# A change to a kernel

A Trainium2 kernel in raw Bass. Each change is traced through the code before it is run; then its result is given, and at the end why.

## The inputs

From the reference program:

~~~python
D_MODEL = 1024
BATCH = 1
SEQ = 256
DEPTH = 2
N_MIXERS = 4
D_FF = 2816
MEM_LEN = 256
X_HEADS = 4
X_HEAD_DIM = 128
X_WIDTH = X_HEADS * X_HEAD_DIM
POOL_WINDOWS = (2, 4, 8, 16)
POOL_GROUPS = len(POOL_WINDOWS)
POOL_GROUP_DIM = D_MODEL // POOL_GROUPS
DIFF_HEAD_DIM = 64
DIFF_HEADS = D_MODEL // (2 * DIFF_HEAD_DIM)
DIFF_QK = DIFF_HEADS * 2 * DIFF_HEAD_DIM
DIFF_V = DIFF_HEADS * 2 * DIFF_HEAD_DIM
Q_BLOCK = 128
MLSTM_HEADS = 4
MLSTM_HEAD_DIM = D_MODEL // MLSTM_HEADS
MLSTM_CONV = 4
MLSTM_CHUNK = 64
GLA_HEADS = 4
GLA_KEY_DIM = D_MODEL // 2 // GLA_HEADS
GLA_VALUE_DIM = D_MODEL // GLA_HEADS
GLA_GATE_RANK = 16
GLA_TAU = 16.0
GLA_CHUNK = 64
NORM_EPS = 1e-6
SUBLN_EPS = 1e-5
POOL_IN = D_MODEL + X_WIDTH
DIFF_IN = 2 * DIFF_QK + DIFF_V + X_WIDTH
MLSTM_IN = 4 * D_MODEL + 2 * MLSTM_HEADS + X_WIDTH
GLA_IN = 2 * GLA_HEADS * GLA_KEY_DIM + 2 * D_MODEL + GLA_GATE_RANK + X_WIDTH
MIX_OUT = D_MODEL + X_WIDTH
DEPTH_2 = 1
N_MEM = 256
NEG_INF = -1e30
def setup_inputs(seed=0):
    out = dict(first_inputs(seed))
    for name, value in second_inputs(seed + 1).items():
        if name != "x":
            out[name + "_2"] = value
    return out
def setup_inputs(seed=0):
    import zlib
    import numpy as np
    out = dict(_drawn_inputs(seed))
    spreads = {}
    factors = {'mem_norm_g': 5.274, 'diff_norm_g': 3.784}
    for name, (base, spread) in spreads.items():
        noise = np.random.default_rng([zlib.crc32(name.encode()), seed]).standard_normal(out[name].shape)
        drawn = base * np.exp(spread * noise) if base else spread * noise
        out[name] = __import__('jax').numpy.asarray(drawn.astype(out[name].dtype))
    for name, factor in factors.items():
        out[name] = (out[name] * factor).astype(out[name].dtype)
    return out
~~~

## The kernel

This version passes the check below. Parts that the changes do not touch are left out, as marked.

~~~python
import math
from contextlib import ExitStack
import numpy as np
import concourse.bass as bass
from concourse import mybir
F32 = mybir.dt.float32
F32R = mybir.dt.float32r
ALU = mybir.AluOpType
ACT = mybir.ActivationFunctionType
AX = mybir.AxisListType
P = 128
D = 1024
S = 256
KT = D // P
D_FF = 2816
MID_TILES = D_FF // P
CHUNK = 2048
POOL_WINDOWS = (2, 4, 8, 16)
RAW = 3
RING = 3
COLS = CHUNK // KT
PAIRS = MID_TILES // 2
MEM_TILE = 0
# ... lines 24 to 46 left out
        at, width = TABLES[name]
# ... lines 48 to 59 left out
        half = rot // 2
        perm = np.zeros((P, P))
        cos, sin = np.ones((P, S)), np.zeros((P, S))
        for base in (0, 64):
# ... lines 64 to 87 left out
class Plan:
# ... lines 89 to 91 left out
        self.bank_reader = []
        self.values = 0
        self.c = self.e = self.read = self.m = self.y = self.j = self.u = self.aux = 0
        self.acts = 0
# ... lines 96 to 110 left out
        self.mem = 0
# ... lines 112 to 118 left out
    def chunk(self, kind, source, amid=None, **k):
        self.chunks.append(source)
        item = dict(k, kind=kind, c=self.c, opened=amid is not None)
        if amid:
            self.add("open", chunk=item)
            amid()
        self.items.append(item)
        self.c += 1
        return item
# ... lines 128 to 149 left out
        for half in range(2):
# ... lines 151 to 162 left out
        it = self.add("prep", gain=gain, resid=resid, first=self.acts, acts_free=self.acts_users,
                      x_new=self.x_new, y=self.y, y_chunk=self.y_chunk, x_turned=self.x_turned, n=self.stat,
                      double=double, wait=wait)
# ... lines 166 to 187 left out
    def down(self, source_name, idx, pairs, mid=None):
# ... lines 189 to 201 left out
    def up(self, source, p):
        for k_half in range(2):
            self.chunk("up", (*source, "gate_up", (p, k_half)), k_half=k_half, e=self.e, m=self.m + p, of="x",
                       acts=self.acts, free=self.bank_free(2), early_half=self.early_half)
# ... lines 206 to 214 left out
        self.early_half = False
        self.used("x")
        for t in range(2):
            self.bank_reader.append(("mid_done", 2 * (self.m + p) + t + 1))
# ... lines 219 to 229 stand in the diff
                          last=(p == PAIRS - 1), mid=m, j=self.acc_j, acc_taken=self.acc_taken, turn=None,
                          moved=m + 1 if p == PAIRS - 2 else None)
        return item
    def ffn(self, up, down, idx, between=()):
# ... lines 234 to 239 left out
                between.pop(0)()
        for p in range(PAIRS - 2, PAIRS):
            self.last_down = self.ffn_down((down, idx), p)
        self.m += PAIRS
# ... lines 244 to 253 stand in the diff
                       of=of, acts=self.acts if of == "x" else self.mem, free=self.bank_free(2))
            self.used(of)
            if between and k_half == 0:
                between()
        if dest == "rg":
            for t in range(2):
                self.bank_reader.append(("gated", t + 1))
            self.e += 2
        else:
            for _ in range(2):
                self.values += 1
                self.bank_reader.append(("values_read", self.values))
            self.e += 2
    def ticks(self, groups):
# ... lines 268 to 271 left out
        while todo or weighed or to_turn or to_show or put_out:
# ... lines 273 to 280 left out
            to_weigh, turned = [], None
# ... lines 282 to 371 left out
        self.base = pl.hn
# ... lines 373 to 416 left out
    def downs(slot, name, idx, pairs, between=None):
        for n, _ in enumerate(pl.down(name, idx, pairs, slot)):
# ... lines 419 to 439 left out
    slot = slots(ticks)
# ... lines 441 to 470 left out
    for _ in down:
# ... lines 472 to 484 left out
    slot = slots(ticks, norms)
    def query(pair, mid=slot):
        pl.project(w, pair * COLS, "q", 2 * pair, mid=mid,
                   factors=[2.0 ** (h + 1) * 64 ** -0.5 for h in (2 * pair, 2 * pair + 1)])
    def key(pair, mid=slot):
# ... lines 490 to 537 left out
    slot = slots(ticks, norms)
    def roped_slot(dest, at, which, read, units=()):
# ... lines 540 to 589 left out
    slot = slots(ticks)
# ... lines 591 to 613 left out
def lay_out_chunk(inputs, source, out):
    name, idx, how, at = source
# ... lines 616 to 620 left out
    elif how == "half":
        k_half, col = at
        v = w.reshape(2, 4, P, -1)[k_half][:, :, col:col + 512]
        out.reshape(P, 4, 512)[...] = v.transpose(1, 0, 2)
    elif how == "cols":
        v = w.reshape(KT, P, -1)[:, :, at:at + COLS].transpose(1, 0, 2)
        out.reshape(P, KT, COLS)[...] = v
# ... lines 628 to 632 left out
        out.reshape(P, 2, D)[...] = v
    else:
        out.reshape(P, 8, COLS)[...] = w.reshape(8, P, COLS).transpose(1, 0, 2)
def build(nc, A, plan):
    items = plan.items
    N = plan.c
    assert len(plan.chunks) == N
    with ExitStack() as ctx:
        def sb(name, shape, dt=F32):
            return ctx.enter_context(nc.sbuf_tensor(name, shape, dt))
        def sem(name):
            return ctx.enter_context(nc.semaphore(name))
        raw = sb("raw", [P, RAW, CHUNK])
# ... lines 646 to 655 stand in the diff
        obuf = sb("obuf", [P, KT, S])
        sq = sb("sq", [P, KT, S])
        four = sb("four", [P, 4, 512])
        masked = sb("masked", [P, 2, 384])
        grow = sb("grow", [P, D])
        rb = sb("rb", [P, 2, S])
        stats = sb("stats", [P, 22])
        head_stats = sb("head_stats", [P, 4, 10])
        small = sb("small", [P, 3, 8])
        lam = sb("lam", [P, 12])
        vecs = sb("vecs", [P, N_VECS])
        both_g = sb("both_g", [P, KT])
# ... lines 668 to 675 left out
        PAD = 16
        padded = work[:, 0:KT * (S + PAD)].rearrange("p (k t) -> p k t", t=S + PAD)
        shifted = [work[:, 2176 + 544 * n:2176 + 544 * (n + 1)].rearrange("p (k t) -> p k t", t=S + PAD)
                   for n in range(2)]
        dests = {"q": q_t, "k": k_t, "xq": obuf[:, 4:8], "mem_k": mem_k[:]}
# ... lines 681 to 683 left out
        mem_base = {"mem": MEM_TILE, "mem2": 4}
# ... lines 685 to 700 left out
        rb_of = {"x": rb[:, 0], "mem": rb[:, 1]}
# ... lines 702 to 714 left out
        prod_bank = [ctx.enter_context(nc.psum_tensor(f"prod{b}", [P, 512], F32)) for b in range(2)]
        aux = ctx.enter_context(nc.psum_tensor("aux", [P, 512], F32))
        o_bank = ctx.enter_context(nc.psum_tensor("o_bank", [P, 2, S], F32))
        acc = [b[:] for b in acc_bank]
        prod_flat = [b[:] for b in prod_bank]
        prod = [b[:].rearrange("p (a b) -> p a b", a=2) for b in prod_bank]
        score = acc[0:2]
        def turned_tokens(t, kt):
            bank = (acc[t], acc[t + 2], aux[:], o_bank[:].rearrange("p a b -> p (a b)"))[kt // 2]
# ... lines 724 to 735 left out
        mem_loaded = sem("mem_loaded")
        mem_tok_loaded = sem("mem_tok_loaded")
        gain_row_loaded = sem("gain_row_loaded")
        hi_done = sem("hi_done")
# ... lines 740 to 745 stand in the diff
        silu_done = sem("silu_done")
        mid_done = sem("mid_done")
        blocks_turned = sem("blocks_turned")
        early_blocks_moved = sem("early_blocks_moved")
# ... lines 750 to 758 left out
        acts_lo = sem("acts_lo")
        mem_hi = sem("mem_hi")
        mem_lo = sem("mem_lo")
# ... lines 762 to 767 left out
        rb_done = sem("rb_done")
# ... lines 769 to 774 left out
        turned = sem("turned")
        turned_read = sem("turned_read")
        o_done = sem("o_done")
# ... lines 778 to 786 left out
        lam_part = sem("lam_part")
        dve_step = sem("dve_step")
        stored = sem("stored")
# ... lines 790 to 796 stand in the diff
            return score[j % 2]
        def turned_at(unit):
            return aux[:] if unit["late"] else acc[2]
        def output_at(unit):
            if unit["out_tiles"] == 2 or unit["half"] == 0:
                return o_bank[:].rearrange("p a b -> p (a b)")
# ... lines 803 to 808 stand in the diff
        def up_bank(it, t):
            return acc[2 + t] if it["c"] in (2, 3) else prod_flat[(it["e"] + t) % 2]
        moved = mid_moved_to.rearrange("p (a t n j) -> p n t a j", a=4, t=2, n=2)
        def mid_parts(m):
            tile = mid_tile(m)
            return [mix[:, tile:tile + 2] for mix in (mix_h, mix_l)]
# ... lines 815 to 828 left out
        def bcast(ap, n):
            return ap.unsqueeze(1).broadcast_to([P, n, S])
        @block.sync
        def _(sp):
# ... lines 833 to 844 left out
            for c in range(RAW, N + RAW):
                if c < N:
                    sp.wait_ge(lo_done, c - RAW + 1)
# ... lines 848 to 854 left out
            for n, b in enumerate(BY_TOKENS):
                t, cols = piece(b)
# ... lines 857 to 860 left out
        def _(pool):
# ... lines 862 to 887 left out
            for it in items:
# ... lines 889 to 907 left out
                elif kind == "load_mem2":
                    pool.wait_ge(chunk_used, it["c"])
                    pool.dma_start(mem_tok, A["mem2"]).then_inc(mem_tok_loaded, 16)
# ... lines 911 to 927 left out
        def _(pe):
            seen = {"x": 0, "mem": 0, "mem2": 0}
            pending, late_half = [], []
            def piece_ready(c, k):
                if k < 3:
                    pe.wait_ge(piece_lo, 3 * c + k + 1)
                else:
                    pe.wait_ge(lo_done, c + 1)
            def column_passes(out, slot, a, moving_hi, moving_lo, first, last):
                wh, wl = w_hi[:, slot, a:a + P], w_lo[:, slot, a:a + P]
                pe.matmul(out, wh, moving_hi, start=first, stop=False, skip_group_check=True)
                pe.matmul(out, wh, moving_lo, start=False, stop=False, skip_group_check=True)
                return pe.matmul(out, wl, moving_hi, start=False, stop=last, skip_group_check=True)
            def token_passes(out, slot, a, still_hi, still_lo, first, last, early=None):
                wh, wl = w_hi[:, slot, a:a + 512], w_lo[:, slot, a:a + 512]
                pe.matmul(out, still_hi, wh, start=first, stop=False, skip_group_check=True)
                pe.matmul(out, still_hi, wl, start=False, stop=False, skip_group_check=True)
                if early:
                    pe.wait_ge(early_lo, early)
# ... lines 947 to 954 stand in the diff
                    bank = acc[2 * h + j]
                    for i in range(2):
                        kt = 4 * h + 2 * j + i
                        for t in range(2):
                            mm = pe.transpose(bank[:, i * S + t * P:i * S + (t + 1) * P],
                                              x[:, t, kt * P:(kt + 1) * P], ident)
                    mm.then_inc(x_turned, 1)
            def turn_tokens(it, t):
                pe.wait_ge(x_new, it["x_new"] + 2 * t + 2)
                reader(pe, it["aux_reader"])
                reader(pe, it["o_free"])
                for n in range(4):
                    for i in range(2):
                        kt = 2 * n + i
                        mm = pe.transpose(turned_tokens(t, kt), x[:, t, kt * P:(kt + 1) * P], ident)
                    mm.then_inc(x_turned, 1)
            def turn_pending():
                while pending:
                    it, half = pending.pop(0)
                    if it["kind"] == "prep_halves":
                        turn_tokens(it, half)
                    else:
                        turn_half(it, half)
            def turn_mid(it):
                pe.wait_ge(mid_done, 2 * it["m"] + 2)
                reader(pe, it["aux_reader"])
                for n in range(2):
                    for t in range(2):
                        mm = pe.transpose(aux[:, n * S + t * P:n * S + (t + 1) * P],
# ... lines 984 to 1007 stand in the diff
                        reader(pe, it["free"][t])
                    for k in range(4):
                        kt = 4 * k_half + k
# ... lines 1011 to 1014 left out
                        elif seen[of] < it["acts"] and (t == 0 or it.get("early_half")):
                            pe.wait_ge(lo_done_of, it["acts"] - KT + kt + 1)
                        if it["c"] in (1, 2) and t == 0:
                            piece_ready(it["c"], k)
                        mm = token_passes(up_bank(it, t), slot, k * 512, hi[:, base + kt, tokens(t)],
# ... lines 1020 to 1022 left out
                    if t == 0:
                        if k_half:
                            mm.then_inc(half_done, 1)
                        if not it.get("early_half"):
                            turn_pending()
                if 1 in parts:
                    if k_half:
                        seen[of] = it["acts"]
                    mm.then_inc(chunk_used, 1)
# ... lines 1032 to 1036 left out
            def down_chunk(it, parts):
                slot = it["c"] % RING
                order = BY_TOKENS if it.get("by_tokens") else range(4)
                for n, b in [(n, order[n]) for part in parts for n in (2 * part, 2 * part + 1)]:
# ... lines 1041 to 1043 left out
                    if b == 2 and it["c"] == 6:
                        pe.wait_ge(mid_done, 4)
                    for i, (high, low) in enumerate(down_tiles(it)):
                        mm = token_passes(acc[b], slot, i * D + 512 * (b // 2), high[:, tokens(t)], low[:, tokens(t)],
                                          it["first"] and i == 0, it["last"] and i == 1)
                    if it["last"] and n < 3:
                        mm.then_inc(acc_done, 1)
                    if n == 3:
                        mm.then_inc(chunk_used, 1)
# ... lines 1053 to 1062 left out
            def group_chunk(it):
                pe.wait_ge(acts_lo, it["acts"])
                for g in range(4):
                    if g < 2:
                        reader(pe, it["free"][g])
                    elif g == 2:
                        reader(pe, it["aux_reader"])
                    for half in range(2):
                        for n in range(2):
                            mm = column_passes(group_bank(it, g)[:, half], it["c"] % RING,
                                               (2 * g + n) * COLS + half * P, acts_h[:, 2 * g + n],
                                               acts_l[:, 2 * g + n], n == 0, n == 1)
                    mm.then_inc(group_done if g < 3 else chunk_used, 1)
                seen["x"] = it["acts"]
# ... lines 1077 to 1083 stand in the diff
                        if "mid" in it:
                            pe.wait_ge(mid_lo, it["mid"] + 1)
                        else:
                            pe.wait_ge(mixed, it["mixed"])
                        if it["first"]:
                            free_accumulators(it)
                if it["kind"] == "cols":
                    columns_chunk(it, parts)
                elif it["kind"] == "group":
                    group_chunk(it)
                elif it["kind"] == "down":
                    down_chunk(it, parts)
                else:
                    tokens_chunk(it, parts)
            def scores(it):
                for unit, comp, j in it["S"]:
                    pe.wait_ge(prod_read, unit["need"])
# ... lines 1101 to 1109 left out
                for t in range(2):
                    for unit, comp, j in it["S"]:
# ... lines 1112 to 1114 left out
                        bank = score_at(j)
                        if unit["table"] == "decay":
                            at, width = ((0, 256), (256, 128))[t]
                            mm = pe.matmul(bank[:, at:at + width], dests[k][r0:r1, kt, t * P:(t + 1) * P],
                                           dests[q][r0:r1, qt, S - width:S], start=True, stop=True)
                        else:
                            at, width = unit["shape"][t]
                            for n in range(unit["tiles"]):
                                mm = pe.matmul(bank[:, at:at + width], dests[q][r0:r1, qt + n, t * P:(t + 1) * P],
# ... lines 1124 to 1127 left out
            def turn_weights(it):
                unit, j = it["T"]
                pe.wait_ge(weights_done, unit["t"])
                bank = turned_at(unit)
# ... lines 1132 to 1138 left out
                for m in range(2):
                    for t, (at, width) in enumerate(unit["shape"]):
                        if m * P < width:
                            mm = pe.transpose(bank[:, out:out + P], p_slots[j % 3][:, at + m * P:at + (m + 1) * P],
# ... lines 1143 to 1201 left out
            for it in items:
# ... lines 1203 to 1230 left out
                elif kind == "spread":
                    pe.wait_ge(rstd_done, it["stat"])
                    reader(pe, it["aux_reader"])
                    for t in range(2):
                        mm = pe.matmul(aux[:, t * P:(t + 1) * P], rstd[it["slot"]][:, t:t + 1].broadcast_to([P, P]),
                                       ident, start=True, stop=True)
                    mm.then_inc(aux_done, 1)
                elif kind == "tick":
                    tick(it)
                elif kind == "rope" and it["which"] == "ret":
                    pe.wait_ge(prod_read, it["read"])
# ... lines 1242 to 1245 left out
                elif kind == "head_turn":
                    pe.wait_ge(hn_scaled, it["scaled"])
                    reader(pe, it["aux_reader"])
                    for h in range(2):
                        for t in range(2):
                            mm = pe.transpose(aux[:, h * S + t * P:h * S + (t + 1) * P], hn_on[:, h, t], ident)
                    mm.then_inc(aux_done, 1)
        @block.scalar
        def _(act):
            state = {"split": 0, "target": RING}
            def split(c):
                act.wait_ge(raw_loaded[c % RAW], 16 * (c // RAW))
                if c >= RING:
                    act.wait_ge(chunk_used, c - RING + 1)
                act.copy(w_hi[:, c % RING], raw[:, c % RAW]).then_inc(hi_done, 1)
# ... lines 1261 to 1265 left out
            def square(source, b, n, fresh=None):
                fresh = b == 0 if fresh is None else fresh
                t, cols = piece(b)
                if fresh and n >= 2:
# ... lines 1270 to 1275 stand in the diff
                for n in range(2):
                    ins = act.copy(in_blocks(mid_parts(m)[0][:, n]), moved[:, n])
                ins.then_inc(mid_hi, 1)
            def acts_pair(it, bank):
                act.wait_ge(x_turned, it["x_turned"] + bank + 1)
                for i in range(2):
                    kt = 2 * bank + i
                    act.activation(acts_h[:, kt], acc[bank][:, i * S:(i + 1) * S], ACT.Copy,
                                   scale=gain_col(it["gain"], kt)).then_inc(acts_hi, 1)
            def split_piece(c, k):
                act.wait_ge(piece_loaded[c][k], 16)
                act.copy(w_hi[:, c, quarter(k)], raw[:, c, quarter(k)]).then_inc(hi_done if k == 3 else piece_hi, 1)
            act.wait_ge(ready, 1)
            act.activation(mem_v[:, 1, 0:1], mem_v[:, 0, 0:1], ACT.Silu)
            act.wait_ge(vecs_loaded, 16)
            for it in items:
# ... lines 1292 to 1297 stand in the diff
                    if kind == "down" and it.get("moved") is not None:
                        act.wait_ge(chunk_used, it["c"])
                        moved_high(it["moved"])
                    if kind == "rows_half" and it["k_half"] and it["dest"] == "rg":
                        act.wait_ge(rstd_done, it["stat"])
                        for t in range(2):
                            if t:
                                act.wait_ge(chunk_used, it["c"] + 1)
                            else:
                                act.wait_ge(half_done, it["half"])
                            act.activation(rg[:, t], prod_flat[(it["e"] + t) % 2], ACT.Silu,
                                           scale=rstd["x"][:, t:t + 1]).then_inc(gated, 1)
                    elif kind == "rows_half" and it["k_half"]:
                        act.wait_ge(rstd_done, it["stat"])
                        r = rstd["x" if it["of"] == "x" else "mem"]
                        for t in range(2):
                            if t:
                                act.wait_ge(chunk_used, it["c"] + 1)
                            else:
                                act.wait_ge(half_done, it["half"])
                            act.activation(tok_dests[it["dest"]][:, t, it["at"]:it["at"] + 512],
                                           prod_flat[(it["e"] + t) % 2], ACT.Copy,
                                           scale=r[:, t:t + 1]).then_inc(values_read, 1)
                    elif kind == "up" and it["k_half"]:
# ... lines 1322 to 1324 left out
                        for t in range(2):
                            if t:
                                act.wait_ge(chunk_used, it["c"] + 1)
                            else:
                                act.wait_ge(half_done, it["half"])
                            m = it["m"]
                            if m:
                                act.wait_ge(mid_done, 2 * m + t - 1)
                            act.activation(gate_s[:, t], up_bank(it, t)[:, 0:S], ACT.Silu,
# ... lines 1334 to 1339 stand in the diff
                                act.wait_ge(group_done, g + 1)
                            else:
                                act.wait_ge(chunk_used, it["c"] + 1)
                            for half in range(2):
                                act.activation(mix_h[:, 2 * g + half], group_bank(it, g)[:, half], ACT.Copy,
                                               scale=gain_col("pool_scale", 2 * g + half)).then_inc(mix_hi, 1)
                    state["target"] = it["c"] + 1 + RING
                elif kind == "turn_mid":
                    act.wait_ge(aux_done, it["aux"] + 1)
                    act.copy(mid_parts(it["m"])[0].rearrange("p a b -> p (a b)"), aux[:]).then_inc(mid_hi, 1)
                elif kind == "first_prep":
                    for kt in range(KT):
# ... lines 1352 to 1359 left out
                    for b in range(4):
                        t, cols = piece(b)
                        ins = square(x[:, t, cols], b, 0)
                    ins.then_inc(squared, 1)
                elif kind == "prep":
                    flush(state["target"] - 1)
                    act.wait_ge(chunk_used, it["acts_free"])
                    act.wait_ge(acts_lo, it["first"])
                    for b in (0, 1):
                        act.wait_ge(x_new, it["x_new"] + b + 1)
                        t, cols = piece(b)
# ... lines 1371 to 1373 left out
                    for b in (2, 3):
                        act.wait_ge(x_new, it["x_new"] + b + 1)
                        t, cols = piece(b)
                        ins = square(x[:, t, cols], b, it["n"])
                        if b == 2 and it["resid"] != "post":
                            flush()
                    ins.then_inc(squared, 1)
                    acts_pair(it, 2)
                    acts_pair(it, 3)
                elif kind == "second_squares":
                    for b in range(4):
                        act.wait_ge(xf_done, b + 1)
                        t, cols = piece(b)
                        ins = square(x[:, t, cols], b, it["n"])
# ... lines 1388 to 1425 left out
                    for kt, tile in zip(it["kts"], it["tiles"]):
                        act.activation(mix_h[:, tile], mem_sources[it["source"]][:, kt], ACT.Copy,
                                       scale=gain_col(it["gain"], kt)).then_inc(mem_hi, 1)
# ... lines 1429 to 1481 left out
        def _(dve):
# ... lines 1483 to 1503 left out
            def lo_pair(it, bank):
                dve.wait_ge(acts_hi, it["first"] + 2 * bank + 2)
                for i in range(2):
                    kt = 2 * bank + i
                    dve.scalar_tensor_tensor(out=acts_l[:, kt], in0=acc[bank][:, i * S:(i + 1) * S],
                                             scalar=gain_col(it["gain"], kt), in1=acts_h[:, kt].bitcast(F32),
                                             op0=ALU.mult, op1=ALU.subtract).then_inc(acts_lo, 1)
            def moved_low(m):
                high, low = mid_parts(m)
                dve.wait_ge(mid_hi, m + 1)
                for n in range(2):
                    ins = dve.tensor_tensor(in_blocks(low[:, n]), moved[:, n], in_blocks(high[:, n].bitcast(F32)),
                                            ALU.subtract)
                ins.then_inc(mid_lo, 1)
            def add_piece(it, b):
                t, cols = piece(b)
                if it["resid"] == "post":
                    dve.scalar_tensor_tensor(out=x[:, t, cols], in0=ybuf[:, t, cols], scalar=rstd["y"][:, t:t + 1],
                                             in1=x[:, t, cols], op0=ALU.mult, op1=ALU.add).then_inc(x_new, 1)
# ... lines 1523 to 1525 left out
                else:
                    dve.wait_ge(chunk_used, it["y_chunk"])
                dve.scalar_tensor_tensor(out=x[:, t, cols], in0=acc[b], scalar=it["resid"], in1=x[:, t, cols],
                                         op0=ALU.mult, op1=ALU.add).then_inc(x_new, 1)
            def scaled_output(it, n):
                b = BY_TOKENS[n]
                t, cols = piece(b)
                dve.wait_ge(y_squared, it["y_copied"] + n + 1)
                dve.tensor_tensor(ybuf[:, t, cols], acc[b], grow[:, cols], ALU.mult).then_inc(y_copied, 1)
            def add_half(it, t):
                dve.wait_ge(rstd_done, it["n"] - 1 + t)
                dve.wait_ge(y_copied, it["y_copied"] + 2 * t + 2)
                for b in (t, t + 2):
                    cols = piece(b)[1]
                    dve.scalar_tensor_tensor(out=x[:, t, cols], in0=ybuf[:, t, cols], scalar=rstd["y"][:, t:t + 1],
                                             in1=x[:, t, cols], op0=ALU.mult, op1=ALU.add).then_inc(x_new, 1)
            def lo_half(it, t, hi_done_of, first, lo_done_of):
                for kt in range(KT):
                    if kt % 2 == 0:
                        dve.wait_ge(hi_done_of, first + kt + 2)
                    dve.scalar_tensor_tensor(out=acts_l[:, kt, tokens(t)], in0=turned_tokens(t, kt),
# ... lines 1547 to 1552 stand in the diff
                    dve.wait_ge(score_done, unit["scored"][comp])
                    reader(dve, unit["slot_free"])
                    dve.tensor_tensor(p[:, 0:S + P], score_at(j)[:, 0:S + P],
                                      table("decay")[:, unit["head"] * 384:(unit["head"] + 1) * 384],
                                      ALU.mult).then_inc(decayed, 1)
                elif unit["out"] != "norm":
                    dve.wait_ge(exp_done, unit["max_n"][comp])
                    own(dve.reciprocal(small[:, j % 3, 6:8], small[:, j % 3, 4:6]))
                    for t, (at, width) in enumerate(unit["shape"]):
                        ins = dve.tensor_scalar(p[:, at:at + width], p[:, at:at + width], small[:, j % 3, 6 + t:7 + t],
                                                None, ALU.mult)
                    ins.then_inc(weights_done, 1)
                elif comp:
# ... lines 1566 to 1573 left out
                    for t, (at, width) in enumerate(unit["shape"]):
                        ins = dve.scalar_tensor_tensor(
                            out=p[:, at:at + width], in0=p[:, at:at + width], scalar=small[:, j % 3, 2 + t:3 + t],
                            in1=p_slots[(j - 1) % 3][:, at:at + width], op0=ALU.mult, op1=ALU.add)
                    ins.then_inc(weights_done, 1)
            def tick(it):
                for unit, comp, j in it["F"]:
                    weights(unit, comp, j)
                for unit in it["L"]:
                    dve.wait_ge(o_hi, unit["o_hi"])
                    for n in range(unit["out_tiles"]):
                        dve.tensor_tensor(mix_l[:, unit["tile"] + n], output_at(unit)[:, n * S:(n + 1) * S],
                                          mix_h[:, unit["tile"] + n].bitcast(F32), ALU.subtract).then_inc(mixed, 1)
                for unit, comp, j in it["S"]:
# ... lines 1588 to 1594 left out
                    else:
                        for t, (at, width) in enumerate(unit["shape"]):
                            ins = dve.tensor_tensor_reduce(
# ... lines 1598 to 1600 left out
                        ins.then_inc(max_done, 1)
            dve.wait_ge(vecs_loaded, 16)
            own(dve.tensor_tensor(both_g[:], vecs[:, GAIN["final_norm_g"]:GAIN["final_norm_g"] + KT],
                                  vecs[:, GAIN["g_pre_mix"]:GAIN["g_pre_mix"] + KT], ALU.mult))
            for it in items:
# ... lines 1606 to 1611 stand in the diff
                        flush(state["target"] - 1 if kind == "down" and it["turn"] else None)
                    c = it["c"]
                    if kind == "down" and it.get("moved") is not None:
                        moved_low(it["moved"])
                    if kind == "up" and it["k_half"]:
# ... lines 1617 to 1620 left out
                        for t in range(2):
                            dve.wait_ge(silu_done, 2 * m + t + 1)
                            if it["turned"] and t == 0:
                                dve.wait_ge(aux_done, it["turned"])
# ... lines 1625 to 1628 left out
                            dve.scalar_tensor_tensor(out=out, in0=up, scalar=rstd["x"][:, t:t + 1], in1=gate,
                                                     op0=ALU.mult, op1=ALU.mult).then_inc(mid_done, 1)
                        if m in plan.moves:
                            dve.wait_ge(mid_done, 2 * m + 2)
                            dve.transpose(mid_blocks, four[:, 1, :]).then_inc(blocks_turned, 1)
# ... lines 1634 to 1656 stand in the diff
                                tile = 2 * g + half
                                dve.wait_ge(mix_hi, it["mix_hi"] + 2 * g + 2)
                                dve.scalar_tensor_tensor(
                                    out=mix_l[:, tile], in0=group_bank(it, g)[:, half],
                                    scalar=gain_col("pool_scale", tile), in1=mix_h[:, tile].bitcast(F32),
                                    op0=ALU.mult, op1=ALU.subtract).then_inc(mixed, 1)
                    state["target"] = c + 1 + RING
                elif kind == "turn_mid":
                    high, low = [part.rearrange("p a b -> p (a b)") for part in mid_parts(it["m"])]
                    dve.wait_ge(mid_hi, it["m"] + 1)
                    dve.tensor_tensor(low, aux[:], high.bitcast(F32), ALU.subtract).then_inc(mid_lo, 1)
                elif kind == "first_prep":
                    for kt in range(KT):
                        dve.wait_ge(acts_hi, kt + 1)
                        dve.scalar_tensor_tensor(out=acts_l[:, kt], in0=q_t[:, kt], scalar=gain_col(it["gain"], kt),
                                                 in1=acts_h[:, kt].bitcast(F32), op0=ALU.mult, op1=ALU.subtract
                                                 ).then_inc(acts_lo, 1)
# ... lines 1674 to 1693 left out
                elif kind == "second_squares":
                    dve.wait_ge(gain_row_loaded, 16)
                    dve.wait_ge(x_turned, it["x_turned"])
                    for b in range(4):
                        t, cols = piece(b)
# ... lines 1699 to 1720 left out
                    for n, (kt, tile) in enumerate(zip(it["kts"], it["tiles"])):
                        dve.wait_ge(mem_hi, it["first"] + n + 1)
                        dve.scalar_tensor_tensor(out=mix_l[:, tile], in0=mem_sources[it["source"]][:, kt],
                                                 scalar=gain_col(it["gain"], kt), in1=mix_h[:, tile].bitcast(F32),
                                                 op0=ALU.mult, op1=ALU.subtract).then_inc(mem_lo, 1)
# ... lines 1726 to 1831 left out
    for it in plan.items:
        kind = it["kind"]
# ... lines 1834 to 1923 left out
        if kind in ("up", "rows_half"):
# ... lines 1925 to 1934 left out
        if kind in ("cols", "rows_half", "group", "up"):
# ... lines 1936 to 1944 left out
    for n, source in enumerate(plan.chunks):
# ... lines 1946 to 1948 left out
    gains.update(mem_norm_g=inputs["mem_norm_g"], pool_scale=inputs["pool_scale"][0],
                 final_norm_g=inputs["final_norm_g"])
# ... lines 1951 to 1968 left out
~~~

## The check

Each version is built for the chip and then run in the instruction-level simulator with its race detector on. The run must end, and the outputs must be finite and agree with the reference within bounds. A version can fail by a data race, a semaphore race, a deadlock, NaN or inf, wrong values, a read of memory that it has not written, or a refusal by the build. The simulator fills memory that was never written with NaN and refuses most reads of bytes that still belong to an earlier tile.

## Change 1, to the kernel above

~~~diff
--- before.py
+++ after.py
@@ -219,11 +219,6 @@
         self.e += 2
     def bank_free(self, n):
         return [self.bank_reader[e - 2] if e >= 2 else None for e in range(self.e, self.e + n)]
-    def to_read(self, n):
-        for _ in range(n):
-            self.read += 1
-            self.bank_reader.append(("prod_read", self.read))
-        self.e += n
     def ffn_down(self, source, p):
         m = self.m + p
         item = self.chunk("down", (*source, "block_rows" if by_blocks(m) else "rows", p), first=(p == 0),
@@ -244,10 +239,14 @@
         self.y += 3
         self.y_chunk = self.c
     def project(self, source, col, dest, at, of="x", mid=None, factors=None):
-        self.chunk("cols", (*source, "cols", col), mid, dest=dest, at=at, of=of, e=self.e, factors=factors,
-                   acts=self.acts if of == "x" else self.mem, free=self.bank_free(1))
+        assert self.e % 2 == 0
+        self.chunk("cols", (*source, "cols", col), mid, dest=dest, at=at, of=of, n=self.read, factors=factors,
+                   acts=self.acts if of == "x" else self.mem, free=self.bank_free(2))
         self.used(of)
-        self.to_read(1)
+        self.read += 1
+        for half in range(2):
+            self.bank_reader.append(("halves_read", 2 * self.read - 1 + half))
+        self.e += 2
     def project_tokens(self, source, col, dest, at, of="x", mid=None, between=None):
         for k_half in range(2):
             self.chunk("rows_half", (*source, "half", (k_half, col)), mid, e=self.e, k_half=k_half, dest=dest, at=at,
@@ -646,10 +645,10 @@
         w_hi = sb("w_hi", [P, RING, CHUNK], F32R)
         w_lo = sb("w_lo", [P, RING, CHUNK], F32R)
         x = sb("x_res", [P, 2, D])
-        acts_h = sb("acts_h", [P, KT, S], F32R)
-        acts_l = sb("acts_l", [P, KT, S], F32R)
-        mix_h = sb("mix_h", [P, 12, S], F32R)
-        mix_l = sb("mix_l", [P, 12, S], F32R)
+        acts = sb("acts", [P, 2, KT, S], F32R)
+        acts_h, acts_l = acts[:, 0], acts[:, 1]
+        mix = sb("mix", [P, 2, 12, S], F32R)
+        mix_h, mix_l = mix[:, 0], mix[:, 1]
         mem_k = sb("mem_k", [P, KT, S])
         mem_v = sb("mem_v", [P, 2, D])
         work = sb("work", [P, 3 * KT * S])
@@ -740,6 +739,10 @@
         lo_done = sem("lo_done")
         chunk_used = sem("chunk_used")
         half_done = sem("half_done")
+        correction_done = sem("correction_done")
+        correction_out = sem("correction_out")
+        features_done = sem("features_done")
+        halves_read = sem("halves_read")
         group_done = sem("group_done")
         prod_read = sem("prod_read")
         values_read = sem("values_read")
@@ -790,7 +793,7 @@
         by_name = {"acts_lo": acts_lo, "y_copied": y_copied, "exp_done": exp_done, "decayed": decayed,
                    "max_done": max_done, "hn_scaled": hn_scaled, "roped": roped, "mixed": mixed, "gated": gated,
                    "turned_read": turned_read, "rb_done": rb_done, "mid_lo": mid_lo, "aux_done": aux_done,
-                   "prod_read": prod_read, "values_read": values_read, "mid_done": mid_done, "turned": turned, "o_done": o_done}
+                   "halves_read": halves_read, "values_read": values_read, "mid_done": mid_done, "turned": turned, "o_done": o_done}
         def score_at(j):
             if j in plan.late_steps:
                 return prod_flat[0]
@@ -803,6 +806,10 @@
             return prod_flat[1] if unit["late_v"] else acc[3]
         def group_bank(it, g):
             return (prod[it["e"] % 2], prod[(it["e"] + 1) % 2], aux[:].rearrange("p (a b) -> p a b", a=2), o_bank)[g]
+        def feature_out(it, half):
+            if it["dest"] == "u":
+                return padded[:, it["at"] + half, PAD:PAD + S]
+            return dests[it["dest"]][:, it["at"] + half]
         def reader(engine, told):
             if told:
                 engine.wait_ge(by_name[told[0]], told[1])
@@ -947,8 +954,8 @@
                 return pe.matmul(out, still_lo, wh, start=False, stop=last, skip_group_check=True)
             def operand(of):
                 if of == "x":
-                    return acts_lo, acts_h, acts_l, 0
-                return mem_lo, mix_h, mix_l, mem_base[of]
+                    return acts_lo, acts_h, acts_l, acts, 0
+                return mem_lo, mix_h, mix_l, mix, mem_base[of]
             def turn_half(it, h):
                 pe.wait_ge(x_new, it["x_new"] + 2 * h + 2)
                 for j in range(2):
@@ -984,24 +991,45 @@
                                           mid_tok[it["m"] % 2][:, t, tokens(n)], ident)
                 mm.then_inc(aux_done, 1)
             def columns_chunk(it, parts):
-                lo_done_of, hi, lo, base = operand(it["of"])
-                slot, bank = it["c"] % RING, prod[it["e"] % 2]
-                if 0 in parts:
-                    reader(pe, it["free"][0])
-                for kt in [kt for part in parts for kt in range(4 * part, 4 * part + 4)]:
-                    if seen[it["of"]] < it["acts"]:
-                        pe.wait_ge(lo_done_of, it["acts"] if it["of"] == "mem2" else it["acts"] - KT + kt + 1)
+                lo_done_of, hi, _, both, base = operand(it["of"])
+                slot, c = it["c"] % RING, it["c"]
+                fresh = seen[it["of"]] < it["acts"]
+                def high_passes(half, kts):
+                    if kts[0] == 0:
+                        reader(pe, it["free"][half])
+                    for kt in kts:
+                        if fresh and half == 0:
+                            pe.wait_ge(lo_done_of, it["acts"] if it["of"] == "mem2" else it["acts"] - KT + kt + 1)
+                        at = kt * COLS + half * P
+                        mm = pe.matmul(prod[half], w_hi[:, slot, at:at + P], both[:, :, base + kt], start=kt == 0,
+                                       stop=False, skip_group_check=True)
+                    if kts[-1] == KT - 1:
+                        mm.then_inc(correction_done, 1)
+                def low_passes(half):
+                    if half == 0:
+                        pe.wait_ge(lo_done, c + 1)
+                    for kt in range(KT):
+                        at = kt * COLS + half * P
+                        mm = pe.matmul(prod[half][:, 0], w_lo[:, slot, at:at + P], hi[:, base + kt], start=False,
+                                       stop=kt == KT - 1, skip_group_check=True)
+                    mm.then_inc(chunk_used if half else features_done, 1)
+                if fresh:
+                    assert parts == (0, 1)
+                    for kts in (range(0, 2), range(2, 4), range(4, 8)):
+                        for half in range(2):
+                            high_passes(half, kts)
+                        turn_pending()
                     for half in range(2):
-                        mm = column_passes(bank[:, half], slot, kt * COLS + half * P, hi[:, base + kt],
-                                           lo[:, base + kt], kt == 0 and half == 0, kt == KT - 1)
-                    if kt == 1:
+                        low_passes(half)
+                    seen[it["of"]] = it["acts"]
+                else:
+                    for half in parts:
+                        high_passes(half, range(KT))
+                        low_passes(half)
                         turn_pending()
-                if 1 in parts:
-                    seen[it["of"]] = it["acts"]
-                    mm.then_inc(chunk_used, 1)
             def tokens_chunk(it, parts):
                 of = it["of"]
-                lo_done_of, hi, lo, base = operand(of)
+                lo_done_of, hi, lo, _, base = operand(of)
                 slot, k_half = it["c"] % RING, it["k_half"]
                 for t in parts:
                     if k_half == 0 and it["c"] != 2:
@@ -1077,7 +1105,7 @@
             def chunk(it, parts):
                 if 0 in parts:
                     if it["c"] >= RAW:
-                        pe.wait_ge(lo_done, it["c"] + 1)
+                        pe.wait_ge(hi_done if it["kind"] == "cols" else lo_done, it["c"] + 1)
                     for told in it["late_readers"]:
                         reader(pe, told)
                     if it["kind"] == "down":
@@ -1270,6 +1298,9 @@
                     act.wait_ge(rstd_done, n - 1)
                 return act.activation(unread[b], source, ACT.Square, scale=D ** -0.5,
                                       accum_out=ss[n % 2][:, t, b // 2:b // 2 + 1])
+            def correction(it, half):
+                act.wait_ge(correction_done, 2 * it["n"] + half + 1)
+                act.copy(feature_out(it, half), prod[half][:, 1]).then_inc(correction_out, 1)
             def moved_high(m):
                 act.wait_ge(early_blocks_moved, 128 * plan.moves[m])
                 act.wait_ge(late_blocks_moved, 128 * plan.moves[m])
@@ -1292,6 +1323,8 @@
                 kind = it["kind"]
                 if kind in ("open", "hi"):
                     flush()
+                    if kind == "open" and it["chunk"]["kind"] == "cols":
+                        correction(it["chunk"], 0)
                 elif kind in ("up", "cols", "rows_half", "down", "group"):
                     if kind != "up" or not it["early_half"]:
                         flush()
@@ -1334,6 +1367,10 @@
                                            scale=rstd["x"][:, t:t + 1]).then_inc(silu_done, 1)
                         if it["early_half"]:
                             flush()
+                    elif kind == "cols":
+                        if not it["opened"]:
+                            correction(it, 0)
+                        correction(it, 1)
                     elif kind == "group":
                         for g in range(4):
                             if g < 3:
@@ -1547,6 +1584,25 @@
                                              scalar=gain_col(it["gain"], kt),
                                              in1=acts_h[:, kt, tokens(t)].bitcast(F32), op0=ALU.mult,
                                              op1=ALU.subtract).then_inc(lo_done_of, 1)
+            def feature_half(it, half):
+                out, n = feature_out(it, half), 2 * it["n"] + half + 1
+                if half:
+                    dve.wait_ge(chunk_used, it["c"] + 1)
+                else:
+                    dve.wait_ge(features_done, it["n"] + 1)
+                dve.wait_ge(correction_out, n)
+                dve.tensor_tensor(out, prod[half][:, 0], out, ALU.add).then_inc(halves_read, 1)
+                dve.wait_ge(halves_read, n)
+                r, factors = rb_of["x" if it["of"] == "x" else "mem"], it["factors"]
+                if half == 0:
+                    dve.wait_ge(rb_done, it["rb"])
+                if factors:
+                    ins = dve.scalar_tensor_tensor(out=out, in0=out, scalar=factors[half], in1=r, op0=ALU.mult,
+                                                   op1=ALU.mult)
+                else:
+                    ins = dve.tensor_tensor(out, out, r, ALU.mult)
+                if half:
+                    ins.then_inc(prod_read, 1)
             def weights(unit, comp, j):
                 p = p_slots[j % 3]
                 if unit["table"] == "decay":
@@ -1606,6 +1662,8 @@
                 kind = it["kind"]
                 if kind == "open":
                     flush()
+                    if it["chunk"]["kind"] == "cols":
+                        feature_half(it["chunk"], 0)
                 elif kind in ("up", "cols", "rows_half", "down", "group"):
                     early = kind == "up" and it["early_half"]
                     if not early:
@@ -1634,23 +1692,9 @@
                         if early:
                             flush()
                     elif kind == "cols":
-                        dve.wait_ge(rb_done, it["rb"])
-                        dve.wait_ge(chunk_used, c + 1)
-                        if it["dest"] == "u":
-                            out = padded[:, it["at"]:it["at"] + 2, PAD:PAD + S]
-                        else:
-                            out = dests[it["dest"]][:, it["at"]:it["at"] + 2]
-                        r, factors = rb_of["x" if it["of"] == "x" else "mem"], it["factors"]
-                        if not factors:
-                            dve.tensor_tensor(out, prod[it["e"] % 2], bcast(r, 2), ALU.mult).then_inc(prod_read, 1)
-                        elif factors[0] == factors[1]:
-                            dve.scalar_tensor_tensor(out=out, in0=prod[it["e"] % 2], scalar=factors[0], in1=bcast(r, 2),
-                                                     op0=ALU.mult, op1=ALU.mult).then_inc(prod_read, 1)
-                        else:
-                            for n in range(2):
-                                ins = dve.scalar_tensor_tensor(out=out[:, n], in0=prod[it["e"] % 2][:, n],
-                                                               scalar=factors[n], in1=r, op0=ALU.mult, op1=ALU.mult)
-                            ins.then_inc(prod_read, 1)
+                        if not it["opened"]:
+                            feature_half(it, 0)
+                        feature_half(it, 1)
                     elif kind == "group":
                         for g in range(4):
                             for half in range(2):
~~~

### Trace

1. Hunks in order.
   - Plan: `to_read` goes. `project` now takes `bank_free(2)`, stores `n=self.read` in place of `e`, appends two `halves_read` entries and advances `e` by 2.
   - Buffers: `acts` [P,2,8,256] and `mix` [P,2,12,256] join the high and low tensors, same total bytes.
   - Semaphores: `correction_done`, `correction_out`, `features_done` and `halves_read` are new; `by_name` swaps `prod_read` for `halves_read`.
   - `feature_out` names one [P,256] destination tile in `padded`, `q_t`, `k_t`, `obuf` or `mem_k`.
   - PE: `operand` returns five values. `columns_chunk` is rewritten on banks `prod[0]` and `prod[1]`. The entry wait of a `cols` chunk becomes `hi_done`.
   - ACT: `correction` copies `prod[half][:, 1]` to the destination.
   - DVE: `feature_half` adds `prod[half][:, 0]`, then scales; the old two-tile scaling goes.

2. Does the arithmetic survive? `high_passes` does `pe.matmul(prod[half], w_hi[:, slot, at:at + P], both[:, :, base + kt], ...)`. The moving operand is [128,2,256], so 512 columns, and the output is 512 fp32, exactly one 2 KiB bank. Column half 0 gets wh·hi and column half 1 gets wh·lo. `low_passes` adds wl·hi to column half 0 over kt 0..7. The sum of both halves is the same three products as `column_passes`. For half 1 the weight offset runs kt*256+128 up to 7*256+128+128 = 2048, the end of the slot. Values and bounds hold.

3. Do the accumulation flags hold? Only kt == 0 has `start`, over the whole bank. Each half owns its own bank, so neither `start` clears the other's bits, even though the fresh path interleaves kts 0-1, 2-3, 4-7. The low matmuls use `start=False` where the bits are set, so they add. This closes.

4. Do the bank counts hold? With `e` even, `bank_free(2)` returns entries e-2 and e-1, the previous users of banks 0 and 1. For the first project, `read` becomes 1 and the entries are `halves_read` 1 and 2. DVE reaches 2*n+half+1 = 1, 2 for n = 0, and 2n+1, 2n+2 for a middle n. `reader(pe, it["free"][half])` runs at kt 0 of each half. A later PE write of the bank therefore follows the DVE read, which itself follows `correction_out`. Whether a left-out line still uses `to_read`, `prod_read` in a reader, or the `e` of a `cols` item is not printed.

5. Is the weight wait enough? `hi_done` rises once per chunk (`split`, or piece k == 3), so c+1 covers `w_hi`. `low_passes(0)` then waits `lo_done` c+1 before reading `w_lo`; half 1 is later on the same engine. This closes.

6. Do the new semaphores deadlock? In the opened case PE runs parts (0,): high 0, low 0, giving `correction_done` 2n+1 and `features_done` n+1. ACT's `correction(it, 0)` at `open` needs only the first; DVE's `feature_half(it, 0)` needs the second and `correction_out` 2n+1. Part 1 then raises `correction_done` to 2n+2 and `chunk_used` to c+1. In the fresh case `correction_done` reaches 2n+2 before `features_done` n+1, and ACT needs nothing later. PE's `lo_done` wait needs DVE's weight split, which comes in a `flush` before `feature_half`. The printed lines form no cycle. The `assert parts == (0, 1)` depends on which projections are opened, which is left out.

7. Are the DVE steps ordered? `feature_half` waits `correction_out` n before reading what ACT wrote to `out`, and waits `halves_read` n before rereading its own result. The add has one PSUM operand, `prod[half][:, 0]`, and one SBUF operand, so the limit of one PSUM tensor input holds. This closes.

8. What holds PE off the bank while ACT reads it? ACT: `act.wait_ge(correction_done, 2 * it["n"] + half + 1)` and then `act.copy(feature_out(it, half), prod[half][:, 1])`. PE raises `correction_done` on the last high matmul of that half, then calls `low_passes(half)`, which issues eight matmuls into `prod[half][:, 0]`. The two column halves are bytes 0-1023 and 1024-2047 of one bank, on all 128 partitions. The bytes are disjoint, but the bank is the same in every quadrant.
   The Trainium skill, PSUM page, says two engines on one bank and quadrant at once raise `PSUM_COLLISION` whether they touch the same bytes or disjoint columns, and that TensorE write with ScalarE read is such a pair; colliding reads return wrong data.

9. Could some wait separate them? Follow half 0 of a non-fresh chunk: `high_passes(0, range(8))` increments `correction_done`; `low_passes(0)` waits only `lo_done` c+1. That semaphore counts the weight split for chunk c and says nothing of ACT's copy. PE waits on `correction_out` nowhere in the printed code; only DVE does. Half 1 has no wait at all before its eight low matmuls: the `lo_done` test is under `if half == 0`. So with n = 0, `correction_done` = 2 releases ACT as PE starts eight matmuls into the same bank.
   In the fresh case the high passes of half 1 (kt 4..7) and `turn_pending` lie between bank 0's last high matmul and its low passes. That may give ACT time for bank 0 but does not order it. Bank 1 has the eight bank-0 low passes in its gap, again timing alone.

10. Does surrounding code rely on bank-wide ordering? `half_done` is raised on bank t = 0 while PE goes on to t = 1 in the other bank. `group` signals each bank after its last matmul. DVE in `scaled_output` waits `y_squared` before reading `acc[b]`. The old `cols` path read its bank only after `chunk_used` c+1, that is after every matmul into it. The change drops that completion for the ACT read, so the conflict is new.

11. Is the early write of `out` also a risk? ACT now writes `q_t`, `k_t`, `obuf` or `padded`, which only DVE wrote in this path before. Earlier PE reads are complete by in-order matmuls behind `correction_done`. Earlier DVE reads of those tiles (for example `first_prep` reads `q_t`) must be ordered with ACT through other waits, partly left out. This stays possible, second to step 8.

12. Weighing: arithmetic, flags, counts and progress close on the printed lines. The unordered pair of ACT's copy from `prod[half][:, 1]` and PE's low matmuls into `prod[half][:, 0]` occurs in every projection, and back to back whenever the chunk is not fresh. It precedes any effect on output values. The forecast is a PSUM bank conflict, reported as a data race at an early projection; the remaining doubt is whether the detector treats disjoint columns of one bank as conflicting.

Verdict before the run: it fails with a data race (chance of passing: 17 in 100).

### Result

The version failed with a data race.

~~~text
PsumBankConflict: PSUM bank conflict (core 0): Activation READ(prod0) and the earlier PE WRITE(prod0) both use PSUM bank 4, partitions 0-31, and nothing orders them: the earlier instruction is PE instruction #856 and engine Activation is only synchronized with PE instructions through #844.
Prior Instruction I-2701 :  PE Matmult out=[dt.float32@prod0_set:[[512, 128], [1, 256]]] in=[dt.float32r@mix_set+1792:[[6144, 128], [1, 256]], dt.float32r@w_lo_set+1792:[[6144, 128], [1, 128]]] start_tensor_calc=False stop_tensor_calc=True tile_size=(128, 128) tile_position=(0, 0)  update:S[features_done]++1
Current Instruction I-9598 : ACT TensorCopy wait:S[correction_done]>=1 out=[dt.float32@mem_k_set:[[2048, 128], [1, 256]]] in=[dt.float32@prod0_set+256:[[512, 128], [1, 256]]]  update:S[correction_out]++1
~~~

## Trying a fix

Steps 8 and 9 found this. PE #844 is bank 0's last high pass; four bank 1 passes and eight low passes end at #856, the write to `prod0`. ACT must wait for `features_done` or `chunk_used`; holding PE on `correction_out` instead would order less before `out` is written.

~~~diff
--- before.py
+++ after.py
@@ -740,5 +740,4 @@
         chunk_used = sem("chunk_used")
         half_done = sem("half_done")
-        correction_done = sem("correction_done")
         correction_out = sem("correction_out")
         features_done = sem("features_done")
@@ -1004,6 +1003,4 @@
                         mm = pe.matmul(prod[half], w_hi[:, slot, at:at + P], both[:, :, base + kt], start=kt == 0,
                                        stop=False, skip_group_check=True)
-                    if kts[-1] == KT - 1:
-                        mm.then_inc(correction_done, 1)
                 def low_passes(half):
                     if half == 0:
@@ -1300,5 +1297,8 @@
                                       accum_out=ss[n % 2][:, t, b // 2:b // 2 + 1])
             def correction(it, half):
-                act.wait_ge(correction_done, 2 * it["n"] + half + 1)
+                if half:
+                    act.wait_ge(chunk_used, it["c"] + 1)
+                else:
+                    act.wait_ge(features_done, it["n"] + 1)
                 act.copy(feature_out(it, half), prod[half][:, 1]).then_inc(correction_out, 1)
             def moved_high(m):
~~~

Both semaphores rise on the last matmul of their bank, so ACT copies after every PE write; DVE follows through `correction_out`, and PE returns only after `halves_read`. ACT now also needs `lo_done` through PE, but its own `flush` comes first and DVE splits before `feature_half`, so no cycle appears. The main remaining risk is ACT's new write of `out` against an earlier reader in left-out lines, or a reader there that still relies on old counts. Chance of passing: 77 in 100.

The patched version passed the check.

The run confirms that the build, the outputs and the race detector accept the order; the patched version was not run on a chip. This is a cure: ACT's read of each bank now follows that bank's last low matmul. It gives up the overlap of ACT's copy with the low passes of its own half, while half 0's copy may still overlap half 1's passes in the other bank. The `features_done` and `chunk_used` waits in `feature_half` are now redundant, since `correction_out` follows them.

## Why change 1 failed

The deciding rule comes from the Trainium skill's PSUM page: two engines that access one bank and quadrant at the same time conflict even at disjoint columns. Before the change a projection was safe because the only engine that read its result from the bank, DVE, waited for `chunk_used` c+1.

A chip could be harmed where the two accesses overlap in time: the page measures a TensorE write against a ScalarE read as `PSUM_COLLISION`, with mostly wrong data in colliding reads. This kernel on a chip: not run.

The trace in hindsight. Steps 8 and 9 decided it, and the message settles step 12's doubt about disjoint columns.

Step 12's "early projection" is borne out by `correction_done>=1`, which is n = 0, half 0. Step 9's sentence "with n = 0, `correction_done` = 2 releases ACT as PE starts eight matmuls into the same bank" is false for that projection: it reads `mem`, for which `seen` starts at 0, so it takes the fresh path. There the eight low matmuls of bank 0 come between the increment to 2 and the low matmuls of bank 1. The fresh-path gap that step 9 allowed for bank 0 ordered nothing.

Step 11's list of tiles leaves out `mem_k`, the destination in the message. The patched version keeps ACT's write to `out`, only later, and passes. That does not show whether the earlier write would have been ordered with every earlier reader.

Steps 4, 6 and 11 rested partly on left-out lines. The patched version keeps the accounting of step 4 and passes.

To carry over. When a consumer's wait is moved earlier to part of a PSUM bank, check whether the producer still writes any column of that bank in the same 32-partition quadrants afterwards, with nothing that orders those writes and the read; disjoint columns do not separate two engines.
